# A change to a kernel

A Trainium2 kernel in raw Bass. Each change is traced through the code before it is run; then its result is given, and at the end why.

## The inputs

From the reference program:

~~~python
D_MODEL = 2048
BATCH = 1
SEQ = 256
DEPTH = 1
DN_HEADS = 16
DN_DK = 128
DN_DV = 128
DN_CONV = 4
DN_CHUNK = 64
DN_QK = DN_HEADS * DN_DK
DN_V = DN_HEADS * DN_DV
DA_HEADS = 16
DA_HEAD_DIM = 64
DA_V_DIM = 2 * DA_HEAD_DIM
DA_QK = DA_HEADS * 2 * DA_HEAD_DIM
DA_V = DA_HEADS * DA_V_DIM
Q_BLOCK = 128
D_FF = -(-8 * D_MODEL // (3 * 256)) * 256
DEEPNORM_ALPHA = (2 * DEPTH) ** 0.25
DEEPNORM_BETA = (8 * DEPTH) ** -0.25
LN_EPS = 1e-5
RMS_EPS = 1e-6
IN_SIZES = (DN_QK, DN_QK, DN_V, DN_V, DN_HEADS, DN_HEADS, DA_QK, DA_QK, DA_V, D_MODEL, D_MODEL)
D_IN = sum(IN_SIZES)
kernel_name = 'hybrid_gdn_diffattn_alibi_deepnorm'
_drawn_inputs = setup_inputs
def setup_inputs(seed: int = 0) -> dict:
    key = jax.random.key(seed)
    ks = jax.random.split(key, 16)
    f32 = jnp.float32
    bounds = _partition_bounds()
    def dense(k, shape, fan_in, gain=1.0):
        return jax.random.normal(k, shape, f32) * (gain * fan_in ** -0.5)
    col_scale = np.ones((D_IN,), np.float32)
    col_scale[bounds[2]:bounds[3]] = DEEPNORM_BETA
    col_scale[bounds[8]:bounds[9]] = DEEPNORM_BETA
    x = jax.random.normal(ks[0], (BATCH, SEQ, D_MODEL), f32)
    w_in = dense(ks[1], (DEPTH, D_MODEL, D_IN), D_MODEL) * jnp.asarray(col_scale)
    conv_w = dense(ks[2], (DEPTH, DN_CONV, 2 * DN_QK + DN_V), DN_CONV)
    a_log = jnp.log(jax.random.uniform(ks[3], (DEPTH, DN_HEADS), f32, 1.0, 16.0))
    dt = jnp.exp(jax.random.uniform(ks[4], (DEPTH, DN_HEADS), f32, math.log(1e-3), math.log(1e-1)))
    dt_bias = dt + jnp.log(-jnp.expm1(-dt))
    dn_norm_w = 1.0 + 0.02 * jax.random.normal(ks[5], (DEPTH, DN_DV), f32)
    da_lambda = 0.1 * jax.random.normal(ks[6], (DEPTH, 4, DA_HEAD_DIM), f32)
    da_norm_w = 1.0 + 0.02 * jax.random.normal(ks[7], (DEPTH, DA_V_DIM), f32)
    w_branch_a = dense(ks[8], (DEPTH, DN_V, D_MODEL), DN_V, DEEPNORM_BETA)
    w_branch_b = dense(ks[9], (DEPTH, DA_V, D_MODEL), DA_V, DEEPNORM_BETA)
    w_out = dense(ks[10], (DEPTH, D_MODEL, D_MODEL), D_MODEL, DEEPNORM_BETA)
    ln_g = 1.0 + 0.02 * jax.random.normal(ks[11], (DEPTH, 2, D_MODEL), f32)
    ln_b = 0.02 * jax.random.normal(ks[12], (DEPTH, 2, D_MODEL), f32)
    w_gate = dense(ks[13], (DEPTH, D_MODEL, D_FF), D_MODEL, DEEPNORM_BETA)
    w_up = dense(ks[14], (DEPTH, D_MODEL, D_FF), D_MODEL, DEEPNORM_BETA)
    w_down = dense(ks[15], (DEPTH, D_FF, D_MODEL), D_FF, DEEPNORM_BETA)
    return {'x': x, 'w_in': w_in, 'conv_w': conv_w, 'a_log': a_log, 'dt_bias': dt_bias,
            'dn_norm_w': dn_norm_w, 'da_lambda': da_lambda, 'da_norm_w': da_norm_w,
            'w_branch_a': w_branch_a, 'w_branch_b': w_branch_b, 'w_out': w_out,
            'ln_g': ln_g, 'ln_b': ln_b, 'w_gate': w_gate, 'w_up': w_up, 'w_down': w_down}
def setup_inputs(seed=0):
    import zlib
    import numpy as np
    out = dict(_drawn_inputs(seed))
    spreads = {}
    factors = {'a_log': 3.048, 'dn_norm_w': 8.0, 'da_lambda': 3.354, 'da_norm_w': 8.0}
    for name, (base, spread) in spreads.items():
        noise = np.random.default_rng([zlib.crc32(name.encode()), seed]).standard_normal(out[name].shape)
        drawn = base * np.exp(spread * noise) if base else spread * noise
        out[name] = __import__('jax').numpy.asarray(drawn.astype(out[name].dtype))
    for name, factor in factors.items():
        out[name] = (out[name] * factor).astype(out[name].dtype)
    return out
~~~

## The kernel

This version passes the check below. Parts that the changes do not touch are left out, as marked.

~~~python
import math
from contextlib import ExitStack
import numpy as np
import concourse.bass as bass
from concourse import mybir
F32 = mybir.dt.float32
I32 = mybir.dt.int32
F32R = mybir.dt.float32r
ALU = mybir.AluOpType
ACT = mybir.ActivationFunctionType
X = mybir.AxisListType.X
P = 128
D = 2048
SEQ = 256
TOK = SEQ // P
KC = D // P
HEADS = 16
HB = 4
NB = HEADS // HB
CH = 64
CONV = 4
D_FF = -(-8 * D // (3 * 256)) * 256
NG = 512
TK = 2
# ... lines 25 to 34 left out
TPG = KC // TK
RING = 4
AHEAD = 3
ALPHA = 2.0 ** 0.25
LAMBDA_INIT = 0.8 - 0.6 * math.exp(0.0)
LN_EPS = 1e-5
RMS_EPS = 1e-6
FG = D_FF // NG
PIECES = [(0, 4), (4, 8), (8, FG)]
BODY = 4 * TPG
N_DN, N_DA = 0, NB * BODY
N_GB = N_DA + NB * BODY
N_BR = N_GB + BODY
N_OUT = N_BR + 2 * BODY
N_FFN = N_OUT + BODY
# ... lines 50 to 64 left out
SC = {"beta": (0, 8), "g": (8, 16), "eg": (16, 24), "tail": (24, 32)}
# ... lines 66 to 68 left out
def build(nc, xT, xrow, weights, w_ab, consts, early, params, lam_in, ln_in, out):
    ctx = ExitStack()
    def sb(name, shape, dt=F32):
        return ctx.enter_context(nc.sbuf_tensor(name, shape, dt))
    def sem(name):
        return ctx.enter_context(nc.semaphore(name))
    with ctx:
        act_x = sb("act_x", [P, 2, KC, SEQ], F32R)
        act_a = sb("act_a", [P, 2, KC, SEQ], F32R)
        dn = ExitStack()
        def tmp(name, shape):
            return dn.enter_context(nc.sbuf_tensor(name, shape, F32))
# ... lines 81 to 95 left out
        act_b = sb("act_b", [P, 2, KC, SEQ], F32R)
        gates = sb("gates", [P, 2, TOK, D])
        y = gates[:, 0]
        lnp = gates[:, 1]
        raw = sb("raw", [P, RING, TK, NG])
        whi = sb("whi", [P, RING, TK, NG], F32R)
        wlo = sb("wlo", [P, RING, TK, NG], F32R)
# ... lines 103 to 107 left out
        sm = sb("sm", [P, 72])
# ... lines 109 to 113 left out
        lnst = sb("lnst", [P, TOK, 4, 6])
        lnmv = sb("lnmv", [P, TOK, 2])
# ... lines 116 to 122 left out
        pg = [[ctx.enter_context(nc.psum_tensor(f"pg{a}{t}", [P, NG], F32)) for t in range(TOK)] for a in range(2)]
        B = [ctx.enter_context(nc.psum_tensor(f"B{i}", [P, NG], F32)) for i in range(4)]
# ... lines 125 to 130 left out
        ident = c("ident")
        B4 = [b[:, :].rearrange("p (h d) -> p h d", h=HB) for b in B]
# ... lines 133 to 140 left out
        def flat(ap):
            return ap.rearrange("p a b -> p (a b)")
        def units(buf):
            return buf[:, :, :, :].rearrange("p t h d -> p (t h) d")
        xt4 = [cT[:, 0], cT[:, 1], cT[:, 2], flat(units(vn)).rearrange("p (h s) -> p h s", h=HB)]
        xres = [b[:, :, :].rearrange("p h s -> p (h s)").rearrange("p (t n) -> p t n", t=TOK) for b in (qT, kT)]
        w_first = flat(AT[:, :, :])[:, 0:NG].rearrange("p (k c) -> p k c", c=2 * HEADS)
        w_ab2 = act_a[:, 0, 0:4, :].rearrange("p a b -> p (a b)").rearrange("p (k c) -> p k c", c=4 * HEADS)
        warm = flat(TTf[:, :, :])
        def xt(a, b):
# ... lines 151 to 156 stand in the diff
        tile_used = sem("tile_used")
        evac = [sem("evac_even"), sem("evac_odd")]
        xt_full = [sem(f"xt_full{i}") for i in range(len(XP))]
        half_full = [sem(f"half_full{i}") for i in range(HALVED)]
        ab_full = sem("ab_full")
        first_hi = sem("first_hi")
        first_lo = sem("first_lo")
        zeros = sem("zeros")
        const_full = sem("const_full")
        ln_full = sem("ln_full")
        xres_full = [sem("xres_full0"), sem("xres_full1")]
        xres_used = sem("xres_used")
        out_full = sem("out_full")
# ... lines 170 to 176 stand in the diff
            pe_z dve_vn pe_so act_s act_o0 pe_ks dve_r pe_o1 dve_o1 pe_qtok act_osq act_sqq
            dve_oh pe_oT act_oT dve_oT
            pe_qkT act_qkT pe_s dve_s1 dve_mx act_exp dve_pd pe_pT act_pT pe_pv act_oss dve_oh2 pe_oT2
            act_oT2 dve_oT2 dve_m pe_mT act_mT dve_mT dve_qs pool_rs dve_ss pool_rinv pool_chain conv_chain build_chain scan_chain da_chain""".split()
        N = {n: sem(n) for n in once + counted}
        class Chain:
            def __init__(self, eng, sm_, base=0):
                self.eng, self.sem, self.base, self.n = eng, sm_, base, 0
            def __call__(self, ins):
                self.n += 1
                ins.then_inc(self.sem, 1)
                self.eng.wait_ge(self.sem, self.base + self.n)
        def hi(buf, k, n, t0=0, t1=SEQ):
            return buf[:, 0, bass.ds(k, n), t0:t1]
        def lo(buf, k, n, t0=0, t1=SEQ):
# ... lines 192 to 214 left out
        def _(sp):
# ... lines 216 to 218 left out
            def w_in(i):
                if i < HALVED:
                    sp.dma_start(raw[:, i, 0], weights[i][:, 0:NG]).then_inc(half_full[i], 16)
                    sp.dma_start(raw[:, i, 1], weights[i][:, NG:2 * NG]).then_inc(raw_full[i], 16)
                else:
                    sp.dma_start(raw[:, i].rearrange("p k n -> p (k n)"), weights[i]).then_inc(raw_full[i], 16)
# ... lines 225 to 235 left out
            def later(m):
                for r in range(RING):
                    sp.wait_ge(hi_done, RING * m + r - RING + 1)
                    sp.wait_ge(lo_done, RING * m + r - RING + 1)
                    sp.dma_start(raw[:, r].rearrange("p k n -> p (k n)"),
                                 weights[bass.ds(RING * m + r, 1)].rearrange("o p n -> (o p) n")
                                 ).then_inc(raw_full[r], 16)
# ... lines 243 to 246 left out
            for g in range(2):
                sp.dma_start(xres[g], xrow[g]).then_inc(xres_full[g], 16)
            for i in range(6):
# ... lines 250 to 252 left out
                if 1 <= i < 5:
                    a = slice((i - 1) * NG, i * NG)
                    sp.dma_start(lnp[:, :, a], ln_in[0, :, :, a]).then_inc(ln_full, 16)
                if i in (3, 5):
                    g = (i + 1) // 2
                    sp.wait_ge(xres_used, g - 1)
                    sp.dma_start(xres[g % 2], xrow[g]).then_inc(xres_full[g % 2], 16)
            at = out_m + 6
            with sp.Fori(at, total // RING) as m:
                later(m)
# ... lines 263 to 269 stand in the diff
            sp.wait_ge(out_full, 16 * 8)
        @block.tensor
        def _(pe):
            def mm(o, l, r, start=True, stop=True):
                return nc.tensor.matmul(o, l, r, start=start, stop=stop)
            def gemm_tile(n, q, a, k0, pair, last):
                r = q % RING
                if isinstance(n, int) and n < HALVED:
                    pe.wait_ge(first_hi, n + 1)
                    pe.wait_ge(first_lo, n + 1)
                else:
                    pe.wait_ge(hi_done, n + 1)
                    pe.wait_ge(lo_done, n + 1)
                for k in range(TK):
                    if isinstance(n, int) and n < HALVED and k == 1:
                        pe.wait_ge(hi_done, n + 1)
                        pe.wait_ge(lo_done, n + 1)
                    for t in range(TOK):
                        xh = a[:, 0, k0 + k, t * P:(t + 1) * P]
                        xl = a[:, 1, k0 + k, t * P:(t + 1) * P]
                        first = k0 + k == 0
                        mm(pg[pair][t][:, :], xh, whi[:, r, k, :], first, False)
# ... lines 292 to 297 stand in the diff
                        pe.wait_ge(N["act_ab2"], 1)
                        pe.wait_ge(N["dve_ab2"], 1)
                    for k in range(8 * (s - 2), 8 * (s - 1)):
                        if k in (8, 12):
                            pe.wait_ge(x_hi, k // 4 + 2)
                            pe.wait_ge(x_lo, k // 4 + 2)
                        for f in range(2):
                            last = mm(B[0][0:4 * HEADS, 0:SEQ], w_ab2[:, k, :], act_x[:, f, k, :],
# ... lines 306 to 315 left out
                if s == 8:
                    pe.wait_ge(N["dve_pro"], 1)
                    mm(B[2][:, 0:32], c("same"), g_all[:, :])
                    mm(B[2][:, 32:64], c("after"), g_all[:, :]).then_inc(N["pe_sc0"], 1)
# ... lines 320 to 326 left out
            def turn_conv(j, kind, half):
                pe.wait_ge(evac[[0, 1, 0][kind]], 2 * j + [1, 1, 2][kind])
# ... lines 329 to 474 left out
            def da_turn(j, which, half, e, first):
# ... lines 476 to 478 left out
                pe.wait_ge(N["dve_oT2"], 1 + HB * j - (1 if which == 0 and not first else 0))
# ... lines 480 to 519 left out
            def turn_rows(cnt):
                pe.wait_ge(N["dve_m"], 1 + cnt + 1)
                pe.wait_ge(N["dve_mT"], 1 + cnt)
                for t in range(TOK):
                    for i in range(4):
                        last = nc.tensor.transpose(B4[t][:, i, :], hraw[:, t, i * P:(i + 1) * P], ident)
                last.then_inc(N["pe_mT"], 1)
            def body(n, g, a, mixes=(), before=None):
                for i in range(4):
                    pair = i % 2
                    pe.wait_ge(evac[pair], g + i // 2)
                    for q in range(TPG):
                        s = i * TPG + q
                        if before:
                            before(s)
                        gemm_tile(n + s, s, a, TK * q, pair, q == TPG - 1)
                        for mix in mixes:
                            mix(s)
# ... lines 538 to 544 left out
            def da_turns(j, s, first):
                for which, slots in enumerate(DA_TURN_FIRST if first else DA_TURN):
                    if s in slots:
                        g = which if first else which + 1
                        da_turn(j, which, slots.index(s), (g % 2, 2 * NB + 2 * j + g // 2 + 1), first)
            body(N_DA, 2 * NB, act_x, [lambda s: dn_scan(NB - 1, s, True), lambda s: da_turns(0, s, True)])
            with pe.Fori(1, NB) as j:
# ... lines 552 to 568 stand in the diff
            pe.wait_ge(N["dve_oT2"], 1 + HEADS)
            g0 = 4 * NB + 2
            pair_of_groups(N_BR, g0, (act_a, act_b), None)
            with pe.Fori(1, NB) as j:
                pair_of_groups(N_BR + 2 * TPG * j, g0 + j, (act_a, act_b), lambda: turn_rows(j - 1))
# ... lines 574 to 590 stand in the diff
            def down(piece, n, g, tiles, buf, cnt, place):
# ... lines 592 to 597 stand in the diff
                        gemm_tile(n + tiles * i + q, tiles * i + q, buf, TK * q, i % 2, q == tiles - 1)
                        if i == 0 and q == 1:
                            turn_rows(cnt - 1)
            ffn_walk(pe, up, down)
        @block.scalar
        def _(act):
            def copy(o, i, scale=1.0):
                return nc.scalar.activation(o, i, ACT.Copy, scale=scale)
            def split(n, s):
                if isinstance(n, int) and n + s + AHEAD >= N_TILES:
                    return
                rounds, r = divmod(s + AHEAD, RING)
# ... lines 610 to 615 stand in the diff
                copy(act_x[:, 0, a:b, :], xt(a, b)).then_inc(x_hi, 1)
            def w_in(i):
                if i < HALVED:
                    act.wait_ge(half_full[i], 16)
                    copy(whi[:, i, 0], raw[:, i, 0]).then_inc(first_hi, 1)
                    act.wait_ge(raw_full[i], 16)
                    copy(whi[:, i, 1], raw[:, i, 1]).then_inc(hi_done, 1)
                else:
                    act.wait_ge(raw_full[i], 16)
                    copy(whi[:, i], raw[:, i]).then_inc(hi_done, 1)
# ... lines 626 to 631 left out
            copy(w_ab2[:, :, 0:2 * HEADS], w_first).then_inc(N["act_ab2"], 1)
# ... lines 633 to 660 left out
            def rows_out(pair, dst, func=ACT.Copy):
                for t in range(TOK):
                    last = nc.scalar.activation(dst(t), pg[pair][t][:, :], func)
                last.then_inc(evac[pair], 1)
            def dn_evac(n, i, j):
                act.wait_ge(tile_used, n)
# ... lines 667 to 672 left out
            def dn_conv(j, s):
                for kind, slots in enumerate(CONV_SLOTS):
                    if s in slots:
# ... lines 676 to 680 left out
                        for i in range(2):
                            h = 2 * half + i
                            last = nc.scalar.activation(cT[:, kind, h, :], B[0][:, i * SEQ:(i + 1) * SEQ], ACT.Copy,
                                                        scale=cw[:, kind, h, CONV - 1:CONV])
# ... lines 685 to 724 left out
            def body(n, evac_fn, mixes=()):
                for s in range(BODY):
                    split(n, s)
                    for mix in mixes:
                        mix(s)
                    if s % TPG == TPG - 1:
                        evac_fn(n + s + 1, s // TPG)
# ... lines 732 to 760 left out
            def da_mix(j, s):
                for h, s0 in enumerate(HEAD_SLOTS):
                    if s == s0 + 1:
                        act.wait_ge(N["dve_mx"], 1 + HB * j + h + 1)
                        for r, (a, b) in enumerate([(0, P), (P, 3 * P)]):
                            for m in range(2):
                                i = 2 * r + m
                                last = nc.scalar.activation(pr[:, m, a:b], pr[:, m, a:b], ACT.Exp,
                                                            bias=sm[:, 28 + i:29 + i], accum_out=sm[:, 32 + i:33 + i])
                        last.then_inc(N["act_exp"], 1)
                for h, s0 in enumerate(HEAD_SLOTS):
                    if s == s0 + 4:
                        act.wait_ge(N["pe_pT"], 1 + HB * j + h + 1)
                        act.wait_ge(N["pe_pv"], 1 + HB * j + h)
                        copy(pT[:, :], B[3][:, 0:3 * P]).then_inc(N["act_pT"], 1)
# ... lines 776 to 781 left out
                    if s == s0 + 7:
                        act.wait_ge(N["pe_oT2"], 1 + HB * j + h + 1)
                        copy(hi(act_b, HB * j + h, 1), B[0][:, 0:SEQ].unsqueeze(1)).then_inc(N["act_oT2"], 1)
# ... lines 785 to 789 left out
            def gb_evac(n, i):
                act.wait_ge(tile_used, n)
                rows_out(i % 2, lambda t: gates[:, 1, t, NG * i:NG * i + NG], ACT.Copy if i < 2 else ACT.Sigmoid)
            def gates_late(s):
                if 24 <= s < 30:
                    a, i = divmod(s - 24, 4)
                    if s == 24:
                        act.wait_ge(evac[0], 4 * NB + 2)
                        act.wait_ge(evac[1], 4 * NB + 1)
                    g = gates[:, a, :, NG * i:NG * i + NG]
                    nc.scalar.activation(g, g, ACT.Sigmoid).then_inc(N["act_sig"], 1)
            body(N_GB, gb_evac, [lambda s: da_mix(NB - 1, s), gates_late])
            def turn_rows(cnt, place):
                buf, k = place
                act.wait_ge(N["pe_mT"], 1 + cnt + 1)
                for t in range(TOK):
                    copy(hi(buf, k, 4, t * P, (t + 1) * P), B4[t]).then_inc(N["act_mT"], 1)
            def pair_of_groups(n, after):
                for s in range(2 * TPG):
                    split(n, s)
                    if s == 1 and after:
                        after()
# ... lines 812 to 844 stand in the diff
                        act.wait_ge(tile_used, n + TPG)
                        act.wait_ge(N["dve_m"], 1 + cnt)
                        for t in range(TOK):
                            last = nc.scalar.activation(vda[:, t, :], pg[0][t][:, :], ACT.Silu)
# ... lines 849 to 860 stand in the diff
            ch = Chain(pool, N["pool_chain"], 1)
            def root(o, x):
                a = half[:, 0:x.shape[1]]
                for i in range(3):
                    ch(G.tensor_tensor(a, o, o, ALU.mult))
                    ch(G.tensor_tensor(a, a, x, ALU.mult))
                    ch(G.tensor_scalar(a, a, -0.5, 1.5, ALU.mult, ALU.add))
# ... lines 868 to 880 left out
        def _(dve):
            V = nc.vector
            def tt(o, a, b, op):
                return V.tensor_tensor(o, a, b, op)
            def ts(o, a, s1, op0, s2=None, op1=None):
                if op1 is None:
                    return V.tensor_scalar(o, a, s1, None, op0)
                return V.tensor_scalar(o, a, s1, s2, op0, op1)
            def stt(o, a, s, b, op0, op1):
                return V.scalar_tensor_tensor(out=o, in0=a, scalar=s, in1=b, op0=op0, op1=op1)
            def seed(o, x):
                return ts(o.bitcast(I32), x.bitcast(I32), -0.5, ALU.mult, float(0x5F3759DF), ALU.add)
            def rsqrt(ch, o, x):
                a = sm[:, 64:64 + x.shape[1]]
                ch(seed(o, x))
                for _ in range(3):
                    ch(stt(a, o, -0.5, o, ALU.mult, ALU.mult))
                    ch(tt(a, a, x, ALU.mult))
                    ch(stt(o, a, 1.5, o, ALU.add, ALU.mult))
            def split(n, s):
                if isinstance(n, int) and n + s + AHEAD >= N_TILES:
                    return
                r = (s + AHEAD) % RING
# ... lines 904 to 909 stand in the diff
                a, b = XP[i]
                dve.wait_ge(x_hi, i + 1)
                tt(act_x[:, 1, a:b, :], xt(a, b), act_x[:, 0, a:b, :], ALU.subtract).then_inc(x_lo, 1)
            def w_in(i):
                if i < HALVED:
                    dve.wait_ge(first_hi, i + 1)
                    tt(wlo[:, i, 0], raw[:, i, 0], whi[:, i, 0], ALU.subtract).then_inc(first_lo, 1)
                    dve.wait_ge(hi_done, i + 1)
                    tt(wlo[:, i, 1], raw[:, i, 1], whi[:, i, 1], ALU.subtract).then_inc(lo_done, 1)
                else:
                    dve.wait_ge(hi_done, i + 1)
                    tt(wlo[:, i], raw[:, i], whi[:, i], ALU.subtract).then_inc(lo_done, 1)
# ... lines 922 to 929 left out
            def prologue(s):
                if s == 4:
                    dve.wait_ge(const_full, 48)
                    tt(pz[0:4 * HEADS, 3, :], ident[0:4 * HEADS, 0:2 * HEADS], ident[0:4 * HEADS, 2 * HEADS:4 * HEADS],
                       ALU.add).then_inc(N["dve_two"], 1)
# ... lines 935 to 942 left out
                if s == 5:
# ... lines 944 to 947 left out
                    stt(pz[:, 1, :], pz[:, 0, :], -1.0, pz[:, 0, :], ALU.mult, ALU.max).then_inc(N["dve_sc0"], 1)
                if s == 6:
# ... lines 950 to 961 left out
                    for t in range(TOK):
                        a = slice(t * HEADS, (t + 1) * HEADS)
                        pro(stt(g_all[:, a], e[:, a], -1.0, pz[:, 3, 0:HEADS], ALU.mult, ALU.mult))
                        g0 = SC["g"][0] + 4 * t
                        pro(V.tensor_copy(scal[:, :, g0:g0 + 4], g_all[:, a].rearrange("p (j h) -> p j h", h=HB)))
                    dve.wait_ge(N["act_lam"], 3)
                    ts(lam[:, 0:1], lam[:, 0:1], lam[:, 1:2], ALU.subtract, LAMBDA_INIT, ALU.add).then_inc(N["dve_pro"], 1)
                if s == 9:
                    dve.wait_ge(N["act_tot"], 1)
            def dn_conv(j, s):
# ... lines 972 to 977 left out
                for kind, slots in enumerate(CONV_SLOTS):
# ... lines 979 to 983 left out
                    for back in range(1, CONV):
                        for i in range(2):
# ... lines 986 to 988 left out
                            ins = stt(dst, B[0][:, i * SEQ:(i + 1) * SEQ - back], w, dst, ALU.mult, ALU.add)
# ... lines 990 to 1090 left out
            def body(n, mixes=()):
                for s in range(BODY):
                    split(n, s)
                    for mix in mixes:
                        mix(s)
# ... lines 1096 to 1107 left out
            def da_mix(j, s, ch):
# ... lines 1109 to 1112 left out
                for h, s0 in enumerate(HEAD_SLOTS):
                    if s == s0:
                        dve.wait_ge(N["pe_s"], 1 + HB * j + h + 1)
                        dve.wait_ge(N["act_oss"], 1 + HB * j + h)
                        for m in range(2):
                            ins = stt(pr[:, m, :], c("negdist"), sm[:, 44 + h:45 + h], B[1 + m][:, 0:3 * P],
                                      ALU.mult, ALU.add)
                        ins.then_inc(N["dve_s1"], 1)
# ... lines 1121 to 1123 left out
                        ts(sm[:, 28:32], sm[:, 24:28], -1.0, ALU.mult).then_inc(N["dve_mx"], 1)
                    if s == s0 + 2:
# ... lines 1126 to 1128 left out
                        for r, (a, b) in enumerate([(0, P), (P, 3 * P)]):
                            ins = ts(pr[:, 1, a:b], pr[:, 1, a:b], sm[:, 37 + 2 * r:38 + 2 * r], ALU.mult)
                        ch(ins)
                        for r, (a, b) in enumerate([(0, P), (P, 3 * P)]):
                            ins = stt(pr[:, 0, a:b], pr[:, 0, a:b], sm[:, 36 + 2 * r:37 + 2 * r], pr[:, 1, a:b],
                                      ALU.mult, ALU.subtract)
                        ins.then_inc(N["dve_pd"], 1)
# ... lines 1136 to 1153 left out
            def turn_rows(cnt, place):
                buf, k = place
                for t in range(TOK):
                    dve.wait_ge(N["act_mT"], 1 + 2 * cnt + t + 1)
                    ins = tt(lo(buf, k, 4, t * P, (t + 1) * P), B4[t], hi(buf, k, 4, t * P, (t + 1) * P), ALU.subtract)
                ins.then_inc(N["dve_mT"], 1)
            def branch(n, j, turned):
                for s in range(2 * TPG):
# ... lines 1162 to 1164 left out
                    if s == TPG - 1:
                        dve.wait_ge(tile_used, n + s + 1)
                        dve.wait_ge(N["pe_qkT"], 1 + 4 * NB)
                        dve.wait_ge(N["pe_mT"], 1 + j)
                        for t in range(TOK):
                            ins = tt(hraw[:, t, :], pg[0][t][:, :], gates[:, 0, t, bass.ds(NG * j, NG)], ALU.mult)
                        ins.then_inc(evac[0], 1)
                    if s == 2 * TPG - 1:
                        dve.wait_ge(tile_used, n + s + 1)
                        for t in range(TOK):
                            ins = tt(vda[:, t, :], pg[1][t][:, :], gates[:, 1, t, bass.ds(NG * j, NG)], ALU.mult)
                        ins.then_inc(evac[1], 1)
                        dve.wait_ge(evac[1], 4 * NB + 2 + j + 1)
                        tt(hraw[:, :, :], hraw[:, :, :], vda[:, :, :], ALU.add).then_inc(N["dve_m"], 1)
            dve.wait_ge(N["act_sig"], 6)
# ... lines 1180 to 1190 stand in the diff
                    ins = stt(y[:, t, g * NG:(g + 1) * NG], xres[g % 2][:, t, :], ALPHA, pg[g % 2][t][:, :],
                              ALU.mult, ALU.add)
                ins.then_inc(evac[g % 2], 1)
                dve.wait_ge(evac[g % 2], 4 * NB + 2 + NB + g // 2 + 1)
                for t in range(TOK):
# ... lines 1196 to 1233 stand in the diff
                dve.wait_ge(evac[0], g + 1)
                dve.wait_ge(N["pe_mT"], 1 + cnt)
                for t in range(TOK):
                    ins = tt(hraw[:, t, :], pg[1][t][:, :], vda[:, t, :], ALU.mult)
                ins.then_inc(N["dve_m"], 1)
                dve.wait_ge(N["dve_m"], 1 + cnt + 1)
                dve.sem_inc(evac[1], 1)
            def down_half(piece, n, g, i, tiles, cnt, place):
                for e in range(2):
                    for q in range(tiles):
                        split(n + 2 * tiles * i, e * tiles + q)
                        if i == e == 0 and q == 1:
                            turn_rows(cnt - 1, place)
                    dve.wait_ge(tile_used, n + 2 * tiles * i + (e + 1) * tiles)
                    for t in range(TOK):
# ... lines 1249 to 1267 stand in the diff
    cc = np.arange(CH)
    ic = i % CH
    out = np.zeros((P, NCONST), np.float32)
    def put(name, a):
        out[:, slice(*CONST[name])] = a
    put("ident", np.eye(P))
# ... lines 1274 to 1295 left out
def kernel(**inputs):
# ... lines 1297 to 1302 left out
    at = {"q": 0, "k": qkv, "v": 2 * qkv, "z": 3 * qkv}
# ... lines 1304 to 1354 left out
~~~

## The check

Each version is built for the chip and then run in the instruction-level simulator with its race detector on. The run must end, and the outputs must be finite and agree with the reference within bounds. A version can fail by a data race, a semaphore race, a deadlock, NaN or inf, wrong values, a read of memory that it has not written, or a refusal by the build. The simulator fills memory that was never written with NaN and refuses most reads of bytes that still belong to an earlier tile. The race detector takes semaphore waits and drains, with what follows from them, as order. Queue order serves between TensorE's matmuls and transposes, except in the row-tile case below; on another engine it does not order a compute instruction's write after an earlier compute instruction's read, whatever the distance. It also counts as data races, when nothing orders them, two engines on one PSUM bank and 32-partition quadrant, reads included; two matmuls from different row tiles of one tiling mode into one bank and quadrant; and two Pool instructions in which different Q7 cores both read or both write the same 16 partitions, the cores being counted from each operand's start partition. A wait on an engine's compute instruction covers its earlier compute instructions. Most reads of SBUF or PSUM bytes last written under another tensor's name are refused, padding included.

## Change 1, to the kernel above

~~~diff
--- before.py
+++ after.py
@@ -151,6 +151,17 @@
             return xt4[a // 4][:, a % 4:a % 4 + b - a, :]
         vr8, vn8, od8 = units(vr), units(vn), units(od)
         zs8 = zs[:, :, :].rearrange("p t n -> p (t n)").rearrange("p (i d) -> p i d", d=P)
+        def ring(r):
+            return whi[:, r], wlo[:, r]
+        def stay(i):
+            return [flat(act_b[:, f, 4 * i:4 * i + 4, :]).rearrange("p (k n) -> p k n", k=TK) for f in range(2)]
+        def out_at(q):
+            return stay(q) if q < RING else ring(q - RING)
+        def ffn_at(f):
+            return ring(f % RING) if f < RING or f >= TPG else stay(f - RING)
+        LAST = 2 * (FG - 8)
+        def end_at(s):
+            return stay(s - 3 * LAST) if 3 * LAST <= s < 3 * LAST + 2 else ring(s % RING)
         raw_full = [sem(f"raw_full{i}") for i in range(RING)]
         hi_done = sem("hi_done")
         lo_done = sem("lo_done")
@@ -170,7 +181,7 @@
         x_hi = sem("x_hi")
         x_lo = sem("x_lo")
         once = """pe_passed pe_ab pe_abT act_ab2 dve_ab2 act_abT dve_two pe_sc0 act_pro dve_pro dve_sc0 act_tot dve_lam act_lam
-            dve_x1 pe_x1T act_x1T dve_x1T act_var act_sig act_xn pro_chain ln_chain""".split()
+            dve_x1 pe_x1T act_x1T dve_x1T pe_y act_var act_sig act_xn pro_chain ln_chain""".split()
         counted = """pe_conv dve_conv act_silu dve_cw act_tap
             dve_rows pe_dt act_decay pe_ktok act_sqk dve_ktail pe_kk dve_at pe_a dve_t pe_p dve_p pe_t
             pe_p21 act_p21 pe_x21 act_x21 pe_v dve_v pe_kq dve_qk
@@ -263,7 +274,7 @@
             sp.wait_ge(N["dve_x1"], 8)
             sp.dma_start(lnp, ln_in[1]).then_inc(ln_full, 16)
             for i in range(8):
-                cq, t = divmod(i, TOK)
+                t, cq = divmod(i, 4)
                 sp.wait_ge(N["dve_x1"], 8 + i + 1)
                 sp.dma_start(out[0, t * P:(t + 1) * P, cq * NG:(cq + 1) * NG], y[:, t, cq * NG:(cq + 1) * NG]
                              ).then_inc(out_full, 16)
@@ -292,6 +303,16 @@
                         mm(pg[pair][t][:, :], xh, wlo[:, r, k, :], False, False)
                         end = mm(pg[pair][t][:, :], xl, whi[:, r, k, :], False, last and k == TK - 1)
                 end.then_inc(tile_used, 1)
+            def half_tile(m, at, x, k0, pair, t, first, last):
+                pe.wait_ge(hi_done, m + 1)
+                pe.wait_ge(lo_done, m + 1)
+                for k in range(TK):
+                    xh = x[:, 0, k0 + k, t * P:(t + 1) * P]
+                    xl = x[:, 1, k0 + k, t * P:(t + 1) * P]
+                    mm(pg[pair][t][:, :], xh, at[0][:, k, :], first and k == 0, False)
+                    mm(pg[pair][t][:, :], xh, at[1][:, k, :], False, False)
+                    end = mm(pg[pair][t][:, :], xl, at[0][:, k, :], False, last and k == TK - 1)
+                return end
             def prologue(s):
                 if s in (2, 3):
                     if s == 2:
@@ -552,17 +573,25 @@
                 body(N_DA + j * BODY, 2 * NB + 2 * j, act_x,
                      [lambda s: da_mix(j - 1, s, True), lambda s: da_turns(j, s, False)])
             body(N_GB, 4 * NB, act_x, [lambda s: da_mix(NB - 1, s, False)])
+            def first_up(n, g):
+                pe.wait_ge(evac[0], g)
+                for t in range(TOK):
+                    for f in range(TPG):
+                        if f % 2 == 0:
+                            pe.wait_ge(N["dve_x1T"], 4 * t + f // 2 + 1)
+                        end = half_tile(n + f, ffn_at(f), act_a, TK * f, 0, t, f == 0, f == TPG - 1)
+                        if t == 0 and f == 1:
+                            turn_x1(0, 3)
+                        if t == 0 and f >= 4:
+                            turn_x1(1, f - 4)
+                        if t == 1:
+                            end.then_inc(tile_used, 1)
             def pair_of_groups(n, g, regs, after, x1=False):
-                for i in range(2):
+                if x1:
+                    first_up(n, g)
+                for i in range(1 if x1 else 0, 2):
                     pe.wait_ge(evac[i], g)
                     for q in range(TPG):
-                        if x1 and i == 0:
-                            if q == 0:
-                                turn_x1(0)
-                            if q % 2 == 0:
-                                pe.wait_ge(N["dve_x1T"], q + 2)
-                            elif q < TPG - 1:
-                                turn_x1(q // 2 + 1)
                         gemm_tile(n + i * TPG + q, q, regs[i], TK * q, i, q == TPG - 1)
                         if i == 0 and q == 1 and after:
                             after()
@@ -574,17 +603,34 @@
             def merged_ready(s):
                 if s in (0, TPG - 2):
                     pe.wait_ge(N["dve_mT"], 1 + NB - (s == 0))
-            body(N_OUT, g0 + NB, act_x, [lambda s: turn_rows(NB - 1) if s == 1 else None], merged_ready)
-            def turn_x1(cq):
-                for t in range(TOK):
-                    i = TOK * cq + t
-                    pe.wait_ge(N["dve_x1"], i + 1)
-                    if i >= 4:
-                        pe.wait_ge(N["dve_x1T"], i - 3)
-                    for q in range(4):
-                        last = nc.tensor.transpose(B4[i % 4][:, q, :],
-                                                   y[:, t, (4 * cq + q) * P:(4 * cq + q + 1) * P], ident)
-                    last.then_inc(N["pe_x1T"], 1)
+            def turn_x1(t, cq):
+                i = 4 * t + cq
+                pe.wait_ge(N["dve_x1"], i + 1)
+                if i >= 4:
+                    pe.wait_ge(N["dve_x1T"], i - 3)
+                for q in range(4):
+                    last = nc.tensor.transpose(B4[i % 4][:, q, :],
+                                               y[:, t, (4 * cq + q) * P:(4 * cq + q + 1) * P], ident)
+                last.then_inc(N["pe_x1T"], 1)
+            for i in range(4):
+                pe.wait_ge(evac[i % 2], g0 + NB + i // 2)
+                if i < 3:
+                    for q in range(TPG):
+                        s = i * TPG + q
+                        merged_ready(s)
+                        gemm_tile(N_OUT + s, s, act_x, TK * q, i % 2, q == TPG - 1)
+                        if s == 1:
+                            turn_rows(NB - 1)
+                else:
+                    m = N_OUT + 3 * TPG
+                    for q in range(TPG):
+                        end = half_tile(m + q, out_at(q), act_x, TK * q, 1, 0, q == 0, q == TPG - 1)
+                    end.then_inc(N["pe_y"], 1)
+                    for o in range(TPG):
+                        q = (o + RING) % TPG
+                        half_tile(m + q, out_at(q), act_x, TK * q, 1, 1, o == 0, o == TPG - 1).then_inc(tile_used, 1)
+                        if o >= 5:
+                            turn_x1(0, o - 5)
             def up(n, g, cnt, place):
                 pair_of_groups(n, g, (act_a, act_a), (lambda: turn_rows(cnt - 1)) if place else None,
                                isinstance(n, int) and n == N_FFN)
@@ -592,6 +638,16 @@
                 pe.wait_ge(N["dve_mT"], 1 + cnt - 1)
                 for i in range(4):
                     pe.wait_ge(evac[i % 2], g + i // 2)
+                    if piece == 2 and i == 3:
+                        for t in range(TOK):
+                            for q in range(tiles):
+                                s = 3 * tiles + q
+                                end = half_tile(n + s, end_at(s), buf, TK * q, 1, t, q == 0, q == tiles - 1)
+                                if t == 1:
+                                    end.then_inc(tile_used, 1)
+                                elif q == tiles - 1:
+                                    end.then_inc(N["pe_y"], 1)
+                        continue
                     for q in range(tiles):
                         if piece == 2 and i == 0 and q == tiles - 2:
                             pe.wait_ge(N["dve_mT"], 1 + cnt)
@@ -610,6 +666,10 @@
                 act.wait_ge(raw_full[r], (16 // RING) * n + 16 * (rounds + 1))
                 act.wait_ge(tile_used, n + s)
                 copy(whi[:, r], raw[:, r]).then_inc(hi_done, 1)
+            def split_to(m, used, at):
+                act.wait_ge(raw_full[m % RING], 16 * (m // RING + 1))
+                act.wait_ge(tile_used, used)
+                copy(at[0], raw[:, m % RING]).then_inc(hi_done, 1)
             def x_in(i):
                 a, b = XP[i]
                 act.wait_ge(xt_full[i], 16)
@@ -812,33 +872,49 @@
             pair_of_groups(N_BR, None)
             with act.Fori(1, NB) as j:
                 pair_of_groups(N_BR + 2 * TPG * j, lambda: turn_rows(j - 1, (act_x, 4 * (j - 1))))
-            for s in range(BODY):
+            def normalize(i, t, cq):
+                act.wait_ge(N["act_var"], TOK * i + t + 1)
+                yv = y[:, t, cq * NG:(cq + 1) * NG]
+                nc.scalar.activation(yv, yv, ACT.Identity, bias=sm[:, 60 + t:61 + t], scale=sm[:, 58 + t:59 + t]
+                                     ).then_inc(N["act_xn"], 1)
+            def split_x1(t, cq):
+                i = 4 * t + cq
+                act.wait_ge(N["pe_x1T"], i + 1)
+                copy(act_a[:, 0, 4 * cq:4 * cq + 4, t * P:(t + 1) * P], B4[i % 4]).then_inc(N["act_x1T"], 1)
+            def split_ffn(f):
+                split_to(N_FFN + f, N_FFN + f - TPG + 1, ffn_at(f))
+            for s in range(2 * TPG + 5):
                 split(N_OUT, s)
                 if s == 1:
                     turn_rows(NB - 1, (act_x, 4 * (NB - 1)))
-            def normalize(i, cq):
-                for t in range(TOK):
-                    act.wait_ge(N["act_var"], i + 1)
-                    yv = y[:, t, cq * NG:(cq + 1) * NG]
-                    nc.scalar.activation(yv, yv, ACT.Identity, bias=sm[:, 60 + t:61 + t], scale=sm[:, 58 + t:59 + t]
-                                         ).then_inc(N["act_xn"], 1)
-            def split_x1(cq):
-                for t in range(TOK):
-                    i = TOK * cq + t
-                    act.wait_ge(N["pe_x1T"], i + 1)
-                    copy(act_a[:, 0, 4 * cq:4 * cq + 4, t * P:(t + 1) * P], B4[i % 4]).then_inc(N["act_x1T"], 1)
+            for q in range(TPG):
+                split_to(N_OUT + 3 * TPG + q, N_OUT + min(2 * TPG + 5 + q, 3 * TPG), out_at(q))
+            split_ffn(0)
+            split_ffn(1)
+            for cq in range(4):
+                normalize(0, 0, cq)
+            for f in range(2, 6):
+                split_ffn(f)
+                split_x1(0, f - 2)
+            normalize(0, 1, 0)
+            split_ffn(6)
+            normalize(0, 1, 1)
+            split_x1(1, 0)
+            split_ffn(7)
+            normalize(0, 1, 2)
+            split_x1(1, 1)
+            split_ffn(8)
+            normalize(0, 1, 3)
+            split_x1(1, 2)
+            split_ffn(9)
+            split_x1(1, 3)
+            split_ffn(10)
+            split_ffn(11)
             def up(n, g, cnt, place):
                 first = isinstance(n, int) and n == N_FFN
-                if first:
-                    normalize(0, 0)
-                    normalize(0, 1)
-                    split_x1(0)
-                for s in range(2 * TPG):
-                    split(n, s)
-                    if first and s in (0, 2, 4):
-                        if s < 4:
-                            normalize(0, s // 2 + 2)
-                        split_x1(s // 2 + 1)
+                for s in range(TPG - 1 if first else 0, 2 * TPG):
+                    if not first or s > TPG:
+                        split(n, s)
                     if s == 1 and place:
                         turn_rows(cnt - 1, place)
                     if s == TPG - 1:
@@ -849,12 +925,16 @@
                         last.then_inc(evac[0], 1)
             def down(piece, n, g, tiles, buf, cnt, place):
                 for s in range(4 * tiles):
-                    split(n, s)
+                    if piece < 2:
+                        split(n, s)
+                    elif s + AHEAD < 4 * tiles:
+                        split_to(n + s + AHEAD, n + min(s, 3 * tiles), end_at(s + AHEAD))
                     if s == 1:
                         turn_rows(cnt - 1, place)
             ffn_walk(act, up, down)
-            for cq in range(4):
-                normalize(1, cq)
+            for t in range(TOK):
+                for cq in range(4):
+                    normalize(1, t, cq)
         @block.gpsimd
         def _(pool):
             G = nc.gpsimd
@@ -904,6 +984,10 @@
                 dve.wait_ge(hi_done, n + s + AHEAD + 1)
                 dve.wait_ge(tile_used, n + s)
                 tt(wlo[:, r], raw[:, r], whi[:, r], ALU.subtract).then_inc(lo_done, 1)
+            def split_to(m, used, at):
+                dve.wait_ge(hi_done, m + 1)
+                dve.wait_ge(tile_used, used)
+                tt(at[1], raw[:, m % RING], at[0], ALU.subtract).then_inc(lo_done, 1)
             pro = Chain(dve, N["pro_chain"])
             V.memset(warm, 0.0).then_inc(zeros, 1)
             def x_in(i):
@@ -1180,11 +1264,18 @@
             branch(N_BR, 0, False)
             with dve.Fori(1, NB) as j:
                 branch(N_BR + 2 * TPG * j, j, True)
-            for g in range(4):
+            for g in range(3):
                 for q in range(TPG):
-                    split(N_OUT, g * TPG + q)
-                    if g == 0 and q == 1:
+                    s = g * TPG + q
+                    if s < 2 * TPG + 5:
+                        split(N_OUT, s)
+                    else:
+                        split_to(N_OUT + s + AHEAD, N_OUT + s, out_at(s - 2 * TPG - 5))
+                    if s == 1:
                         turn_rows(NB - 1, (act_x, 4 * (NB - 1)))
+                if g == 2:
+                    for q in range(AHEAD, TPG):
+                        split_to(N_OUT + 3 * TPG + q, N_OUT + 3 * TPG, out_at(q))
                 dve.wait_ge(tile_used, N_OUT + (g + 1) * TPG)
                 dve.wait_ge(xres_full[g % 2], 16 * (g // 2 + 1))
                 for t in range(TOK):
@@ -1196,38 +1287,72 @@
                     ins = V.bn_stats(lnst[:, t, g, :], y[:, t, g * NG:(g + 1) * NG])
                 ins.then_inc(xres_used, 1)
             lnc = Chain(dve, N["ln_chain"])
-            def moments():
-                for t in range(TOK):
-                    lnc(V.bn_aggr(lnmv[:, t, :], lnst[:, t, :, :].rearrange("p g s -> p (g s)")))
-                lnc(ts(sm[:, 56:58], lnmv[:, :, 1], LN_EPS, ALU.add))
-                rsqrt(lnc, sm[:, 58:60], sm[:, 56:58])
-                stt(sm[:, 60:62], lnmv[:, :, 0], -1.0, sm[:, 58:60], ALU.mult, ALU.mult).then_inc(N["act_var"], 1)
-            def gain(i, cq):
+            def moments(t):
+                lnc(V.bn_aggr(lnmv[:, t, :], lnst[:, t, :, :].rearrange("p g s -> p (g s)")))
+                lnc(ts(sm[:, 56 + t:57 + t], lnmv[:, t, 1:2], LN_EPS, ALU.add))
+                rsqrt(lnc, sm[:, 58 + t:59 + t], sm[:, 56 + t:57 + t])
+                stt(sm[:, 60 + t:61 + t], lnmv[:, t, 0:1], -1.0, sm[:, 58 + t:59 + t], ALU.mult, ALU.mult
+                    ).then_inc(N["act_var"], 1)
+            def gain(i, t, cq):
                 a = slice(cq * NG, (cq + 1) * NG)
-                for t in range(TOK):
-                    dve.wait_ge(N["act_xn"], 8 * i + TOK * cq + t + 1)
-                    lnc(tt(y[:, t, a], y[:, t, a], lnp[:, 0, a], ALU.mult))
-                    tt(y[:, t, a], y[:, t, a], lnp[:, 1, a], ALU.add).then_inc(N["dve_x1"], 1)
-            def split_x1(cq):
-                for t in range(TOK):
-                    i = TOK * cq + t
-                    dve.wait_ge(N["act_x1T"], i + 1)
-                    tt(act_a[:, 1, 4 * cq:4 * cq + 4, t * P:(t + 1) * P], B4[i % 4],
-                       act_a[:, 0, 4 * cq:4 * cq + 4, t * P:(t + 1) * P], ALU.subtract).then_inc(N["dve_x1T"], 1)
+                dve.wait_ge(N["act_xn"], 8 * i + 4 * t + cq + 1)
+                lnc(tt(y[:, t, a], y[:, t, a], lnp[:, 0, a], ALU.mult))
+                tt(y[:, t, a], y[:, t, a], lnp[:, 1, a], ALU.add).then_inc(N["dve_x1"], 1)
+            def split_x1(t, cq):
+                i = 4 * t + cq
+                dve.wait_ge(N["act_x1T"], i + 1)
+                tt(act_a[:, 1, 4 * cq:4 * cq + 4, t * P:(t + 1) * P], B4[i % 4],
+                   act_a[:, 0, 4 * cq:4 * cq + 4, t * P:(t + 1) * P], ALU.subtract).then_inc(N["dve_x1T"], 1)
+            def split_ffn(f):
+                split_to(N_FFN + f, N_FFN + f - TPG + 1, ffn_at(f))
+            def last_group(t):
+                yv = y[:, t, 3 * NG:4 * NG]
+                ins = stt(yv, xres[1][:, t, :], ALPHA, pg[1][t][:, :], ALU.mult, ALU.add)
+                if t == 1:
+                    ins.then_inc(evac[1], 1)
+                    dve.wait_ge(evac[1], 4 * NB + 2 + NB + 2)
+                else:
+                    lnc(ins)
+                lnc(V.bn_stats(lnst[:, t, 3, :], yv))
+                moments(t)
+            dve.wait_ge(N["pe_y"], 1)
+            dve.wait_ge(xres_full[1], 32)
+            last_group(0)
+            dve.wait_ge(ln_full, 64)
+            split_ffn(0)
+            split_ffn(1)
+            gain(0, 0, 0)
+            gain(0, 0, 1)
+            split_ffn(2)
+            split_x1(0, 0)
+            gain(0, 0, 2)
+            split_x1(0, 1)
+            split_ffn(3)
+            split_x1(0, 2)
+            gain(0, 0, 3)
+            split_ffn(4)
+            split_x1(0, 3)
+            split_ffn(5)
+            dve.wait_ge(tile_used, N_FFN)
+            last_group(1)
+            split_ffn(6)
+            gain(0, 1, 0)
+            split_ffn(7)
+            split_x1(1, 0)
+            gain(0, 1, 1)
+            split_x1(1, 1)
+            split_ffn(8)
+            gain(0, 1, 2)
+            split_x1(1, 2)
+            split_ffn(9)
+            gain(0, 1, 3)
+            split_x1(1, 3)
+            split_ffn(10)
+            split_ffn(11)
             def up(n, g, cnt, place):
                 first = isinstance(n, int) and n == N_FFN
-                if first:
-                    dve.wait_ge(xres_used, 4)
-                    moments()
-                    dve.wait_ge(ln_full, 64)
-                    gain(0, 0)
-                    split_x1(0)
-                for s in range(2 * TPG):
+                for s in range(TPG + 1 if first else 0, 2 * TPG):
                     split(n, s)
-                    if first and s in (0, 2, 4):
-                        gain(0, s // 2 + 1)
-                    if first and s in (1, 3, 5):
-                        split_x1((s + 1) // 2)
                     if s == 1 and place:
                         turn_rows(cnt - 1, place)
                 dve.wait_ge(tile_used, n + 2 * TPG)
@@ -1249,19 +1374,48 @@
                         yv = y[:, t, (2 * i + e) * NG:(2 * i + e + 1) * NG]
                         ins = stt(yv, yv, ALPHA if piece == 0 else 1.0, pg[e][t][:, :], ALU.mult, ALU.add)
                     ins.then_inc(evac[e], 1)
-                    if piece == 2:
-                        dve.wait_ge(evac[e], g + i + 1)
+            def down_last(n, g, tiles, cnt, place):
+                for i in range(4):
+                    for q in range(tiles):
+                        s = i * tiles + q
+                        if i < 3:
+                            split_to(n + s + AHEAD, n + s, end_at(s + AHEAD))
+                        if s == 1:
+                            turn_rows(cnt - 1, place)
+                    if i == 2:
+                        for s in range(3 * tiles, 4 * tiles - AHEAD):
+                            split_to(n + s + AHEAD, n + 3 * tiles, end_at(s + AHEAD))
+                    if i < 3:
+                        dve.wait_ge(tile_used, n + (i + 1) * tiles)
+                    for t in range(TOK):
+                        if i == 3 and t == 0:
+                            dve.wait_ge(N["pe_y"], 2)
+                        if i == 3 and t == 1:
+                            dve.wait_ge(tile_used, n + 4 * tiles)
+                        yv = y[:, t, i * NG:(i + 1) * NG]
+                        ins = stt(yv, yv, 1.0, pg[i % 2][t][:, :], ALU.mult, ALU.add)
+                        if i < 3 and t == 1:
+                            ins.then_inc(evac[i % 2], 1)
+                            dve.wait_ge(evac[i % 2], g + i // 2 + 1)
+                        else:
+                            lnc(ins)
+                        if i == 3:
+                            lnc(V.bn_stats(lnst[:, t, i, :], yv))
+                            moments(t)
+                            dve.wait_ge(ln_full, 80)
+                            for cq in range(4):
+                                gain(1, t, cq)
+                    if i < 3:
                         for t in range(TOK):
-                            ins = V.bn_stats(lnst[:, t, 2 * i + e, :], y[:, t, (2 * i + e) * NG:(2 * i + e + 1) * NG])
+                            ins = V.bn_stats(lnst[:, t, i, :], y[:, t, i * NG:(i + 1) * NG])
                         lnc(ins)
             def down(piece, n, g, tiles, buf, cnt, place):
-                for i in range(2):
-                    down_half(piece, n, g, i, tiles, cnt, place)
+                if piece == 2:
+                    down_last(n, g, tiles, cnt, place)
+                else:
+                    for i in range(2):
+                        down_half(piece, n, g, i, tiles, cnt, place)
             ffn_walk(dve, up, down)
-            moments()
-            dve.wait_ge(ln_full, 80)
-            for cq in range(4):
-                gain(1, cq)
 def _constants():
     i = np.arange(P)
     same = (i[:, None] // CH == i[None, :] // CH)
~~~

### Trace

1. Hunks in order.
   - Helpers `ring`, `stay` (act_b as four weight slots), `out_at`, `ffn_at`, `end_at`; new semaphore `pe_y`.
   - SP: the output order becomes t-major.
   - PE: `half_tile`; `first_up` (pg[0], act_a, `tile_used`); `turn_x1(t, cq)` on B0..B3; output group 3 split by t; last down group split by t.
   - ACT: `split_to`, `normalize`, `split_x1`, `split_ffn`, and a hand-written order of them; shortened `up`; `down` for piece 2.
   - DVE: `split_to`, output groups 0..2, `moments(t)`, `gain(i, t, cq)`, `last_group`, a hand-written order, `down_last`.

2. Constants: TPG = 8, RING = 4, AHEAD = 3, FG = 11, BODY = 32, NB = 4, so N_FFN = N_OUT + 32. The last down piece has 6 tiles per group. `stay(i)` takes 4·256 = 1024 elements of act_b, viewed as [2, 512], in F32R like `whi`. The shapes agree with `at[0][:, k, :]`, and no new memory is taken.

3. Output group 3, slots. ACT's loop ends at s = 20, which splits tile N_OUT+23. Then q = 0..3 go to act_b after `tile_used` N_OUT+21..24. The branch reads of act_b end at N_OUT, so they are over. q = 4..7 go to ring 0..3 after N_OUT+24, when tiles 20..23 are done. On DVE, s = 21, 22, 23 do q = 0, 1, 2, and q = 3..7 follow with N_OUT+24. PE needs none of these for its tile 23, so no cycle arises here.

4. Does `last_group(0)` meet PE in one bank? PE adds `pe_y` after all eight t = 0 halves in pg[1][0], then writes pg[1][1]. Each is a [P, 512] fp32 tensor, which is a whole 2 KiB bank. DVE waits `pe_y` 1 and reads pg[1][0] only. The Trainium skill's PSUM page puts collisions per bank and quadrant, so the two stay apart.

5. Does removing `dve.wait_ge(xres_used, 4)` leave the `bn_aggr` reads open? In `last_group(0)`, `lnc(ins)` and `lnc(V.bn_stats(...))` wait on later DVE instructions, and those waits cover the bn_stats of groups 0..2. `xres_full[1]` reaches 32 because SP needs only `xres_used` 2 for group 3, and DVE gives 3.

6. Reuse of slots by the first FFN tiles. `split_ffn(f)` waits `tile_used` N_FFN+f-7. The t = 1 halves run q = 4,5,6,7,0,1,2,3, giving N_OUT+25..32. f = 0 waits N_OUT+25, when ring(0) is free; f = 3 waits N_OUT+28, ring(3); f = 4 waits N_OUT+29, stay(0); f = 7 waits N_OUT+32, stay(3). f = 8 goes back to ring(0) and waits N_FFN+1, the last read of tile 0. The memory is ordered.

7. Order of the three queues, first part. PE at o = 5, 6, 7 calls `turn_x1(0, 0..2)` and needs `dve_x1` 1, 2, 3. DVE gives 1 and 2 after `split_ffn(1)`. Its `split_ffn(2)` needs N_OUT+27, which PE reaches at o = 2. `split_x1(0,0)` needs pe_x1T 1, issued after o = 5. `gain(0,0,2)` gives 3, `split_x1(0,1)` and `(0,2)` follow, and `gain(0,0,3)` gives 4. PE goes into `first_up` with evac[0] met by group 2; f = 0 and 1 run, and `turn_x1(0,3)` gives pe_x1T 4. ACT and DVE finish `split_x1(0,3)` and `split_ffn(5)`. No stall so far.

8. Middle part. DVE passes `tile_used` N_FFN, since all eight t = 1 halves are done, and runs `last_group(1)`, so act_var is 2. ACT does `normalize(0,1,0)`, then `split_ffn(6)` with N_FFN-1. DVE does `split_ffn(6)`, and `gain(0,1,0)` makes dve_x1 5. PE at t = 0, f = 4 does `turn_x1(1,0)`: it needs dve_x1 5 and dve_x1T 1, both met. ACT does normalize 1, `split_x1(1,0)`, `split_ffn(7)`. DVE does `split_ffn(7)`, `split_x1(1,0)`, and `gain(0,1,1)` makes dve_x1 6. PE at f = 5 does `turn_x1(1,1)` with 6. ACT does normalize 2 and `split_x1(1,1)`; DVE does `split_x1(1,1)`.

9. Next on every queue: can f = 8 be split yet?
   - DVE's next call is `split_ffn(8)`. It waits `hi_done` N_FFN+9, then `tile_used` N_FFN+8-8+1 = N_FFN+1. Only after it stands `gain(0, 1, 2)`, the one that brings dve_x1 to 7.
   - ACT's next call is `split_ffn(8)`, with `act.wait_ge(tile_used, used)` at N_FFN+1 before the copy that would raise `hi_done`.
   - PE at t = 0, f = 6 runs its half tile (hi_done and lo_done N_FFN+7 are met, dve_x1T 4 is met), then `if t == 0 and f >= 4: turn_x1(1, f - 4)` with f = 6. There i = 4 + 2 = 6, and `pe.wait_ge(N["dve_x1"], i + 1)` asks for 7.
   - `tile_used` rises in `first_up` only under `if t == 1:`, so N_FFN+1 comes after t = 0, f = 7.

10. Could something else release it? dve_x1 is incremented only in `gain`; calls made so far are (0,0,0..3), (0,1,0), (0,1,1), which is 6. `tile_used` stands at N_FFN, since group 3 adds eight and the t = 0 halves of `first_up` add none. SP can only fill `raw` and wait. So PE waits for DVE's seventh gain, DVE waits for ACT's copy of tile 8 and for N_FFN+1, and ACT waits for PE's N_FFN+1. The cycle is closed, whatever the timing.

11. Remaining places. `up` resumes with `split` at s = 9 for tile N_FFN+12, so tiles 8..11 are each split once. In the last piece `end_at` sends s = 18, 19 to act_b and 20..23 to ring 0..3. Which buffer piece 2 reads stands in left-out lines (`ffn_walk`), and the run does not get that far. evac[1] for the second `up` group is met by `last_group(1)`.

12. Weighing: memory reuse, banks and statistics before the stall close by their waits. The cycle at `split_ffn(8)` against `turn_x1(1, 2)` is certain on every schedule and comes before any doubtful place. The forecast is a deadlock, with PE waiting at dve_x1 7 and ACT at `tile_used` N_FFN+1.

Verdict before the run: it deadlocks (chance of passing: 3 in 100).

### Result

The version deadlocked.

~~~text
DeadlockException: Deadlock detected!
simulate(): machine quiescent with 8 timeline(s) still parked — deadlock:
  Core 0: DVE waits for ACT, ACT waits for PE, PE waits for DVE.
  The program has branches, so an instruction said to be still to come may never run.
  Core 0: DVE is stuck at I-13049 (EventSemaphore, just before kernel.py:964): hi_done (Sem104) is 392 and must be >= 393. ACT I-9752 (Activation, kernel.py:661) would add 1, but ACT is stuck at it; 207 more instructions would add to it.
  Core 0: ACT is stuck at I-9752 (Activation, kernel.py:661): tile_used (Sem106) is 384 and must be >= 385. PE I-5110 (Matmult, kernel.py:285) would add 1, but comes 23 instructions after I-5083, where PE is stuck; 215 more instructions would add to it.
  Core 0: PE is stuck at I-5083 (EventSemaphore, just before kernel.py:612): dve_x1 (Sem142) is 6 and must be >= 7. DVE I-13054 (TensorTensor, kernel.py:964) would add 1, but comes 3 instructions after I-13049, where DVE is stuck; 9 more instructions would add to it.
  Core 0: PL is stuck at I-14108 (EventSemaphore, just after kernel.py:948): barrier_Pool_Activation_PE_DVE_SP_gather (Sem96) is 0 and must be >= 4. SP I-14105 (Drain, just after kernel.py:279) would add 1, but comes 26 instructions after I-280, where SP is stuck; 3 more instructions would add to it.
  Core 0: SP is stuck at I-280 (EventSemaphore, just before kernel.py:251): hi_done (Sem104) is 392 and must be >= 393. ACT I-9752 (Activ
~~~

## Trying a fix

Steps 9 and 10 found this cycle: DVE lacks hi_done 393, ACT lacks tile_used 385, PE lacks dve_x1 7. With PE's turns and tile 8's slot left as they are, the repair has to bring dve_x1 to 8 before DVE waits for tile 8, because `turn_x1(1, 3)` would stall likewise; `normalize(0, 1, 3)` has to precede ACT's wait for tile 8 too.

~~~diff
--- before.py
+++ after.py
@@ -904,6 +904,6 @@
             normalize(0, 1, 2)
             split_x1(1, 1)
+            normalize(0, 1, 3)
             split_ffn(8)
-            normalize(0, 1, 3)
             split_x1(1, 2)
             split_ffn(9)
@@ -1342,9 +1342,9 @@
             gain(0, 1, 1)
             split_x1(1, 1)
+            gain(0, 1, 2)
+            gain(0, 1, 3)
             split_ffn(8)
-            gain(0, 1, 2)
             split_x1(1, 2)
             split_ffn(9)
-            gain(0, 1, 3)
             split_x1(1, 3)
             split_ffn(10)
~~~

PE can finish both turns at t = 0, then reach t = 1, f = 0 with dve_x1T 5 and raise tile_used to 385. Tile 8 follows; dve_x1T 7 and 8 come before f = 4 and 6 need them. All counts and slot waits stay. Left-out `ffn_walk` buffers and the untested last piece are the remaining risk, though its printed waits close. Chance of passing: 84 in 100.

The patched version passed the check.

The pass confirms that with `normalize(0, 1, 3)` and the last two `gain` calls ahead of `split_ffn(8)` all three queues finish; the patched version was not run on a chip. It cures the fault and keeps every slot wait, both passes and the other interleaving. It gives up an overlap that could not happen, tile 8's split ahead of those gains. The forecast's doubt over left-out `ffn_walk` did not come true in the simulator. The check asked for no other mending.

## Why change 1 failed

The rule comes from the code: tile 8 reuses ring(0), whose release is counted only in the t = 1 pass, so nothing that the t = 0 pass waits for may queue behind its split. Before the change each `gemm_tile` raised the count after both token halves, and the turns stood between those tiles. A chip would hang as well: the Trainium skill's page on debugging hangs lists unsatisfiable semaphore waits as a cause.

The trace in hindsight. Steps 9 and 10 decided it, and they hold. The result confirms steps 7 and 8 up to the stall. Step 11 left the buffer of piece 2 open, since it stands in left-out lines; the patched version ran through the last piece in the simulator without an objection, which says nothing about a chip. No second fault showed behind the deadlock.

To carry over. When a matmul group is split into two passes and only the second raises the slot-release count, check on each helper engine that the first split whose slot wait needs a count from the second pass comes after everything on that engine that the first pass still waits for.
